# Transformer block with gated feed-forward, convolution, stick-breaking and forget-gate attention

A Trainium2 kernel in raw Bass, and a series of changes to it. Each change is traced through the code, then its result is given.

The kernel builds one instruction list per engine in `Queue` objects, and `run` replays each list inside its engine's block. Order between engines comes from tokens: `do` returns a semaphore and a count, and `wait` puts that count in front of a later instruction. Weights arrive through `stream`, are split into a high and a low part, and are consumed in order by `take`; matmuls write eight PSUM banks guarded by `open_bank` and `bank_free`. `weave` interleaves dense projections with attention steps: `scores1` writes scores to banks and softplus values to `sb_t`, `sticks` subtracts running sums and exponentiates, and `mix1` multiplies the weights with the values. Buffers in the arena share bytes by offset, so their live ranges must not overlap.

## The inputs

The reference program's inputs, by name, type and shape:

~~~text
x: float32 [1, 512, 1024]
c: float32 [1, 1024]
w_ada: float32 [1, 1024, 9216]
b_ada: float32 [1, 9216]
norm1_g: float32 [1, 1024]
ffn1_w_gu: float32 [1, 1024, 5632]
ffn1_w_down: float32 [1, 2816, 1024]
norm2_g: float32 [1, 1024]
w_mix_in: float32 [1, 1024, 5120]
b_merge: float32 [1, 2, 1024]
conv_w: float32 [1, 3, 512]
w_conv_out: float32 [1, 512, 1024]
w_attn_out: float32 [1, 512, 1024]
w_out: float32 [1, 1024, 1024]
norm3_g: float32 [1, 1024]
ffn2_w_gu: float32 [1, 1024, 5632]
ffn2_w_down: float32 [1, 2816, 1024]
final_g: float32 [1024]
p_2: float32 [1, 1, 512, 256]
norm_mix_g_2: float32 [1, 1024]
w_in_2: float32 [1, 1024, 7184]
b_f_2: float32 [1, 16]
gmlp_ln_g_2: float32 [1, 1024]
gmlp_ln_b_2: float32 [1, 1024]
gmlp_w_s_2: float32 [1, 8, 128, 128]
gmlp_b_s_2: float32 [1, 8, 128]
w_branch_a_2: float32 [1, 1024, 1024]
w_branch_b_2: float32 [1, 1024, 1024]
w_out_2: float32 [1, 1024, 1024]
norm_ffn_g_2: float32 [1, 1024]
w_up_2: float32 [1, 1024, 5632]
conv_w_2: float32 [1, 3, 5632]
conv_b_2: float32 [1, 5632]
w_down_2: float32 [1, 2816, 1024]
norm_ple_g_2: float32 [1, 1024]
w_ple_2: float32 [1, 256, 1024]
w_ple_gate_2: float32 [1, 1024, 1024]
norm_final_g_2: float32 [1024]
~~~

## The kernel

This version passes the check below. Parts that the changes do not touch are left out, as marked.

~~~python
from contextlib import ExitStack
import numpy as np
from concourse import mybir
ACT = mybir.ActivationFunctionType
ALU = mybir.AluOpType
F32 = mybir.dt.float32
F32R = mybir.dt.float32r
BF16 = mybir.dt.bfloat16
P = 128
T = 512
D = 1024
ND = D // P
NFF = 22
HALF = NFF // 2
NB = T // P
EPS = 1e-6
KB = 1024
SQRT, LOG_EXP, SILU = 3, 6, 18
N_RAW = 4
N_MORE = 14
N_SPLIT = 6
VEC = {}
NVEC = 0
# ... lines 24 to 32 left out
    def __init__(self, handle):
        self.handle = handle
        self.n = 0
    def bump(self, by):
        self.n += by
        return (self, self.n)
class Queue:
    def __init__(self, sem):
        self.sem = sem
        self.prog = []
        self.seen = {}
    def wait(self, *tokens):
        for sem, value in tokens:
            if self.seen.get(id(sem), 0) < value:
                self.seen[id(sem)] = value
                self.prog.append((None, sem.handle, value))
    def do(self, fn, sig=True):
        if not sig:
            self.prog.append((fn, None, 0))
            return None
        self.prog.append((fn, self.sem.handle, 1))
        return self.sem.bump(1)
    def dma(self, fn, sem):
        self.prog.append((fn, sem.handle, 16))
        return sem.bump(16)
    def run(self, engine):
        for fn, handle, value in self.prog:
            if fn is None:
                engine.wait_ge(handle, value)
            else:
                ins = fn(engine)
                if handle is not None:
                    ins.then_inc(handle, value)
class Tile:
    def __init__(self, name, hi, lo, tok_h, tok_l, slot):
        self.name, self.hi, self.lo = name, hi, lo
        self.tok_h, self.tok_l, self.slot = tok_h, tok_l, slot
class Pair:
    def __init__(self, hi, lo, n):
        self.hi, self.lo = hi, lo
        self.tok_h = [[None, None] for _ in range(n)]
        self.tok_l = [[None, None] for _ in range(n)]
    def set(self, k, th, tl):
        self.tok_h[k] = [th, th]
        self.tok_l[k] = [tl, tl]
MIX1 = (8, 4, 0, 14, 18, 9, 5, 1, 15, 19, 10, 6, 2, 11, 7, 3, 24, 25, 26, 27, 28, 29)
MIX2 = (4, 18, 26, 19, 27, 5, 20, 28, 21, 29, 22, 30, 0, 23, 31, 1, 2, 3, 6, 7)
FULL = slice(0, T)
HALVES = (slice(0, T // 2), slice(T // 2, T))
def block_kernel(nc, io):
    ctx = ExitStack()
    base = (nc.sbuf_base + 63) // 64 * 64
    def sb(name, shape, dt, at):
        return nc.alloc_sbuf_tensor_at(name, shape, dt, offset=base + at)
    def semaphore(name):
        return Sem(ctx.enter_context(nc.semaphore(name)))
# ... lines 89 to 136 left out
    def ar(name, shape, dt, kb):
        return sb(name, shape, dt, arena + int(kb * KB))
# ... lines 139 to 153 left out
    ff_a = [ar(f"ff_a{i}", [P, T], F32, 50 + 2 * i) for i in range(3)]
    ff_c = [ar(f"ff_c{i}", [P, T], F32, 56 + 2 * i) for i in range(3)]
    qs_t = [[ar(f"qs{s}{p}", [P, T], F32R, 10 * s + 2 * p) for p in range(2)] for s in range(2)]
    ks_t = [[ar(f"ks{s}{p}", [P, T], F32R, 10 * s + 4 + 2 * p) for p in range(2)] for s in range(2)]
    kl_t = [ar(f"kl{s}", [P, T], F32R, 10 * s + 8) for s in range(2)]
    v_a = ar("v_a", [P, NB, T], F32, 20)
    oa_f = ar("oa_f", [P, 4, T], F32, 28)
    oa_hi = ar("oa_hi", [P, 4, T], F32R, 12)
    oa_lo = ar("oa_lo", [P, 4, T], F32R, 28)
    yc_hi = ar("yc_hi", [P, 4, T], F32R, 0)
    yc_lo = ar("yc_lo", [P, 4, T], F32R, 36)
    yc_f = ar("yc_f", [P, 4, T], F32, 36)
    ga_t = [ar(f"ga_t{d}", [P, T], F32, 44 + 2 * d if d < 6 else 2 * d - 4) for d in range(ND)]
    yb_t = ar("yb_t", [P, ND, T], F32, 56)
    ma_hi = ar("ma_hi", [P, ND, T], F32R, 12)
    ma_lo = ar("ma_lo", [P, ND, T], F32R, 28)
    sg_a = [ar(f"sg_a{i}", [P, T], F32, 72 + 2 * i) for i in range(2)]
    sb_t = [ar(f"sb_t{i}", [P, 1536], F32, 56 + 6 * i) for i in range(2)]
    sp_hi = ar("sp_hi", [P, 1536], F32R, 68)
    sp_lo = ar("sp_lo", [P, 1536], F32R, 74)
    cv_v = ar("cv_v", [P, T + 2], F32, 80)
    cv_y = ar("cv_y", [P, T], F32, 82.5)
    v_b = [ar(f"v_b{i}", [P, NB, T], F32, (64, 20)[i]) for i in range(2)]
    ob_f = ar("ob_f", [P, ND, T], F32, 32)
# ... lines 178 to 201 left out
    bank = [ctx.enter_context(nc.psum_tensor(f"bank{i}", [P, T], F32)) for i in range(8)]
    bank_free = [[] for _ in range(8)]
    ncs = nc.dram_tensor("ncs_scratch", [16, T], F32, kind="Internal").ap()
    ple_d = nc.dram_tensor("ple_scratch", [P, ND, T], F32, kind="Internal").ap()
    e_d = nc.dram_tensor("e_scratch", [P, ND, P], F32, kind="Internal").ap()
    sp = Queue(None)
    pe = Queue(semaphore("s_pe"))
    act = Queue(semaphore("s_act"))
    dve = Queue(semaphore("s_dve"))
    pool = Queue(semaphore("s_pool"))
    def mm(out, lhsT, rhs, start, stop, sig=False):
        return pe.do(lambda e: e.matmul(out, lhsT, rhs, start=start, stop=stop, skip_group_check=True), sig)
    def tr(out, in_, sig=False):
        return pe.do(lambda e: e.transpose(out, in_, ident[:, :]), sig)
    def actv(out, in_, func, **kw):
        return act.do(lambda e: e.activation(out, in_, func, **kw))
    def tt(out, a, b, op, q=dve):
        return q.do(lambda e: e.tensor_tensor(out, a, b, op))
    def stt(out, a, s, b, op0, op1):
        return dve.do(lambda e: e.scalar_tensor_tensor(out, a, s, b, op0, op1))
    def ts(out, a, s1, s2, op0, op1=None):
        if op1 is None:
            return dve.do(lambda e: e.tensor_scalar(out, a, s1, s2, op0=op0))
        return dve.do(lambda e: e.tensor_scalar(out, a, s1, s2, op0=op0, op1=op1))
    def recip(out, a):
        return dve.do(lambda e: e.reciprocal(out, a))
    def fill(q, ap, value):
        return q.do(lambda e: e.memset(ap, value))
    def copy(out, a):
        return dve.do(lambda e: e.tensor_copy(out, a))
    def table(i):
        act.do(lambda e: e.add_instruction(mybir.InstLoadActFuncSet(
            name=nc.get_next_instruction_name(), engine=mybir.EngineType.Activation, ins=[], outs=[],
            act_func_set_id=i)), sig=False)
    def f32(ap):
        return ap.bitcast(F32)
    def vec(name, i):
        c = VEC[name] + i
        return vecs[:, c:c + 1]
    def split_to(hi, lo, src, tok, free=(), q=dve):
        act.wait(tok, *free)
        th = actv(hi, src, ACT.Copy)
        q.wait(tok, th)
        tl = tt(lo, src, f32(hi), ALU.subtract, q)
        return th, tl
    stream = []
    raw_sem = [semaphore(f"s_raw{i}") for i in range(N_RAW + N_MORE)]
    raw_free = [[] for _ in range(N_RAW)]
    def raw_slot(i):
        if i < N_MORE:
            return raw_more[i], (raw_sem[N_RAW + i], 16), []
        i -= N_MORE
        return w_raw[i % N_RAW], (raw_sem[i % N_RAW], 16 * (i // N_RAW + 1)), raw_free[i % N_RAW]
# ... lines 255 to 257 left out
    mod_tok = {}
    def weight(name, src, n=1024):
        stream.append(("w", name, src, n))
    def ada(col):
        stream.append(("a", col, io["w_ada"][col], D))
    def load_next():
# ... lines 264 to 272 left out
    def prep_next(q=dve):
# ... lines 274 to 293 left out
        if st["load"] < st["prep"] + N_RAW:
            load_next()
    def pump():
        while st["prep"] < len(stream) and st["prep"] != st["hold"]:
            if stream[st["prep"]][0] == "w" and split_free[st["split"] % N_SPLIT] is None:
                return
            prep_next()
    def take(name):
        if st["take"] >= len(ready):
            pump()
        t = ready[st["take"]]
        st["take"] += 1
        assert t.name == name, (t.name, name)
        return t
    def release(tile, tok):
        split_free[tile.slot] = [tok]
    class Banks:
        def __init__(self, ids):
            self.ids, self.i = ids, 0
        def next(self):
            b = self.ids[self.i % len(self.ids)]
            self.i += 1
            return b
    def open_bank(b):
        pe.wait(*bank_free[b])
        bank_free[b] = None
    def one(b, piece, part, rhs, half, start, stop):
        kc, tile, col = piece
        c = FULL if half is None else HALVES[half]
        w = (tile.lo if part == 1 else tile.hi)[:, col:col + P]
        x = (rhs.lo if part == 2 else rhs.hi)[:, kc, c]
        toks = (rhs.tok_l if part == 2 else rhs.tok_h)[kc]
        pe.wait(tile.tok_l if part == 1 else tile.tok_h)
        pe.wait(*(toks if half is None else toks[half:half + 1]))
        return mm(bank[b][:, c], w, x, start, stop, sig=stop)
    def single(b, pieces, rhs, half=None, tail=0):
# ... lines 330 to 336 left out
        def __init__(self, outs, rhs):
            self.outs, self.rhs = outs, rhs
            for b, _ in outs:
                open_bank(b)
# ... lines 341 to 349 left out
    def finish(gen):
        t = None
        for t in gen:
            pass
        return t
    def chunks(tile, n=ND, col=0):
        return [(k, tile, col + P * k) for k in range(n)]
    def dense(names, rhs, banks, evac):
        for i, name in names:
            t = take(name)
            b = banks.next()
            for tok in single(b, chunks(t), rhs):
                yield
            release(t, tok)
            evac(i, b, tok)
            pump()
    def natural(names, lhs, banks, evac):
        bs = [banks.next() for _ in range(NB)]
        for b in bs:
            open_bank(b)
        toks = [None] * NB
        for j, name in enumerate(names):
            tile = take(name)
            for x in range(2):
                k = 2 * j + x
                for i, b in enumerate(bs):
                    for part in (0, 2, 1):
                        w = (tile.lo if part == 2 else tile.hi)[:, T * x:T * (x + 1)]
                        a = (lhs.lo if part == 1 else lhs.hi)[:, k, P * i:P * (i + 1)]
                        pe.wait(tile.tok_l if part == 2 else tile.tok_h)
                        pe.wait(*(lhs.tok_l if part == 1 else lhs.tok_h)[k])
                        end = part == 1 and x == 1 and (i == NB - 1 or j == len(names) - 1)
                        t = mm(bank[b][:, :], a, w, k == 0 and part == 0, k == 2 * len(names) - 1 and part == 1,
                               sig=end)
                        if end:
                            toks[i] = t
                        yield
            release(tile, t)
            if j < len(names) - 1:
                pump()
        for i, (b, tok) in enumerate(zip(bs, toks)):
            evac(i, b, tok)
        pump()
    def drain(gen):
        for _ in gen:
            pass
    def weave(main, steps, per, skip=0):
        due = float(skip)
        alive = True
        for s in [[]] + steps:
            for f in s:
                f()
            while alive and due >= 1:
                due -= 1
                try:
                    next(main)
                except StopIteration:
                    alive = False
            due += per
        drain(main)
# ... lines 410 to 412 left out
    ssq_free = [[], []]
    def stat(d, half=None, fold=False, adder=pool):
        hs = (0, 1) if half is None else (half,)
        c = FULL if half is None else HALVES[half]
# ... lines 417 to 419 left out
        for x in range(2 if fold else 1):
# ... lines 421 to 434 left out
            for h in hs:
                ssq_last[x][h] = t
                sq_free[x][s][h] = [t]
    def sums(half, fold=False):
        out = bank[6 + half]
        open_bank(6 + half)
        pe.wait(set_tok)
        group = [(ssq[0], ones, 0)]
        if fold:
            group += [(ssq[1], ones, 2), (ssq[0], eps, 2)]
        for x in range(2 if fold else 1):
            pe.wait(ssq_last[x][half])
        for i in range(2):
            c = 256 * half + P * i
# ... lines 449 to 453 left out
        return t
    def inverse(half, tok, fold=False):
        b = 6 + half
        c = slice(2 * half, 2 * half + 2)
# ... lines 458 to 466 left out
        return t2 if fold else t, t
    def spread(half, col, toks, start):
        b = 6 + half
        pe.wait(id_tok, *toks)
        for i in range(2):
            w = col[:, 2 * half + i:2 * half + i + 1].to_broadcast([P, P])
            t = mm(bank[b][:, P * i:P * (i + 1)], w, ident[:, :], start and i == 0, True, sig=i == 1)
        return t
    class Normed:
        def __init__(self, u, half, inv_tok, gain, shift, free):
            self.u, self.half, self.gain, self.shift = u, half, gain, shift
            self.inv_tok, self.free = inv_tok, free
            self.n = 0
# ... lines 480 to 500 left out
        def low(self, d):
            c, s = HALVES[self.half], d % 4
            x, hi = u0[s][:, :], f32(self.u.hi[:, d, c])
            dve.wait(self.u.tok_h[d][self.half], *self.free)
            if self.shift:
                t = stt(self.u.lo[:, d, c], x, self.shift(d), hi, ALU.add, ALU.subtract)
# ... lines 507 to 511 left out
    u_free = [[], []]
    def last_halves(last, rhs, banks, evac, fold=False):
        table(SQRT)
        for d, pieces, _ in last:
# ... lines 516 to 530 left out
        def some(n):
            for _ in range(n):
                next(gen, None)
# ... lines 534 to 539 left out
        return it, ends
    def boundary(last, rhs, banks, evac, gain, shift, names, fold=False):
        it, ends = last_halves(last, rhs, banks, evac, fold)
        u = Pair(u_hi, u_lo, ND)
# ... lines 544 to 605 left out
    def ffn_tiles(tag, w_gu, w_dn, first=0, between=lambda: None):
        for h in range(2):
            for m in range(HALF * h, HALF * (h + 1)):
                if m >= first:
                    weight(f"{tag}g{m}", io[w_gu][m])
                    weight(f"{tag}u{m}", io[w_gu][NFF + m])
                between()
            for d in range(ND):
                weight(f"{tag}d{h}{d}a", io[w_dn][d, h, :, 0:768], 768)
                weight(f"{tag}d{h}{d}b", io[w_dn][d, h, :, 768:1408], 640)
                between()
# ... lines 617 to 652 left out
    def last_dense(names, rhs, banks, evac):
# ... lines 654 to 664 left out
        return [(6 + i, chunks(t), (t,)) for i, t in enumerate(tiles)]
    def residual(d, b, tok, half, col=None):
        c = FULL if half is None else HALVES[half]
        dve.wait(tok, *(h_tok[d] if half is None else h_tok[d][half:half + 1]))
# ... lines 669 to 677 left out
    def evac_queries(c, b, tok, scale):
        s = c % 2
        act.wait(tok, *slot_free[s])
        for p in range(2):
            own = slice(64 * p, 64 * p + 64)
            t = actv(qs_t[s][p][own, :], bank[b][own, :], ACT.Copy, scale=scale)
        dve.wait(t)
        for p in range(2):
            own, other = slice(64 * p, 64 * p + 64), slice(64 - 64 * p, 128 - 64 * p)
            t = stt(qs_t[s][p][other, :], bank[b][own, :], scale, f32(qs_t[s][p][own, :]), ALU.mult, ALU.subtract)
        bank_free[b] = [t]
        qk_tok["q", c] = t
    def evac_keys(c, b, tok):
        s = c % 2
        act.wait(tok, *slot_free[s])
        for p in range(2):
            own = slice(64 * p, 64 * p + 64)
            t = actv(ks_t[s][p][own, :], bank[b][own, :], ACT.Copy)
        dve.wait(t)
        for p in range(2):
            own = slice(64 * p, 64 * p + 64)
            t = tt(kl_t[s][own, :], bank[b][own, :], f32(ks_t[s][p][own, :]), ALU.subtract)
        bank_free[b] = [t]
        for p in range(2):
            own, other = slice(64 * p, 64 * p + 64), slice(64 - 64 * p, 128 - 64 * p)
            t = copy(ks_t[s][p][other, :], ks_t[s][p][own, :])
        qk_tok["k", c] = t
    def score(out, c, p, queries, keys, keys_on_rows, start, stop=False, sig=False):
        s, own = c % 2, slice(64 * p, 64 * p + 64)
        pe.wait(qk_tok["q", c], qk_tok["k", c])
        q, k = qs_t[s][p][:, queries], ks_t[s][p][:, keys]
        mm(out, *((k, q) if keys_on_rows else (q, k)), start, False)
        q, k = qs_t[s][p][own, queries], kl_t[s][own, keys]
        return mm(out, *((k, q) if keys_on_rows else (q, k)), False, stop, sig=sig)
    def mod_col(s, n, d):
        return (3 * s + n) * ND + d
# ... lines 714 to 716 left out
    def some_ada():
        if ada_left:
            ada(ada_left.pop(0))
    weight("pt", io["pt"])
    weight("ple0", io["w_ple"][0])
    weight("ple1", io["w_ple"][1])
    st["hold"] = len(stream)
    first_outs = ("g0", "u0", "g1", "u1", "g2", "u2")
    for i, c in enumerate(first_cols):
        ada(c)
        if i in (1, 3, 5):
            for x in first_outs[i - 1:i + 1]:
                weight("1" + x, io["w_gu_1"][(NFF if x[0] == "u" else 0) + int(x[1])])
    ffn_tiles("1", "w_gu_1", "w_dn_1", first=3, between=some_ada)
    for j in (12, 16, 13, 17):
        weight(f"m{j}", io["w_mix"][j])
    for k in range(4):
        weight(f"mv{k}", io["w_mix_v"][k])
    for j in MIX1 + (30, 31):
        weight(f"m{j}", io["w_mix"][j])
        if not 12 <= j < 20:
            some_ada()
    for j in range(4):
        weight(f"co{j}", io["w_co"][j])
    for j in range(4):
        weight(f"ao{j}", io["w_ao"][j])
    for j in range(32, 40):
        weight(f"m{j}", io["w_mix"][j])
    for j in range(ND):
        weight(f"wo{j}", io["w_o1"][j])
    assert not ada_left
    ffn_tiles("2", "w_gu_2", "w_dn_2")
    for j in (16, 24, 17, 25):
        weight(f"n{j}", io["w_in"][j])
    weight("nf", io["w_f"], 128)
    for x in range(2):
        for k in range(4):
            weight(f"nz{x}{k}", io["w_in_z"][x, k])
    for x in range(2):
        for k in range(4):
            weight(f"nv{x}{k}", io["w_in_v"][x, k])
    for j in MIX2:
        weight(f"n{j}", io["w_in"][j])
    for j in range(8):
        weight(f"ng{j}", io["w_in_g"][j])
    for j in range(8):
        weight(f"ba{j}", io["w_ba"][j])
    for j in range(8):
        weight(f"bb{j}", io["w_bb"][j])
    for j in range(8, 16):
        weight(f"ng{j}", io["w_in_g"][j])
    for j in range(8):
        weight(f"xo{j}", io["w_o2"][j])
# ... lines 770 to 773 left out
    def load(q, dst, src, *waits):
        q.wait(*waits)
        s = semaphore(f"s_in{len(in_sems)}")
        in_sems.append(s)
        return q.dma(lambda e: e.dma_start(dst, src), s)
# ... lines 779 to 843 left out
    open_bank(7)
    pe.wait(set_tok, ssq_last[0][0])
    for i in range(NB):
        t = mm(bank[7][:, i:i + 1], ssq[0][:, P * i:P * (i + 1)], ones[:, :], i == 0, True, sig=i == NB - 1)
# ... lines 848 to 854 left out
    open_bank(6)
    pe.wait(id_tok, t)
    for i in range(NB):
        it = mm(bank[6][:, P * i:P * (i + 1)], inv[:, i:i + 1].to_broadcast([P, P]), ident[:, :], i == 0, True, sig=i == NB - 1)
# ... lines 859 to 881 left out
    N_DVE = 3
    def first_high(d):
        tg = gain_of(0, d)
        x = u0_full[d % 2][:, :]
        dve.wait(tg, it, *uf[d % 2])
        tx = stt(x, hres[:, d, :], gmul[:, d:d + 1], bank[6][:, :], ALU.mult, ALU.mult)
        bank_free[6] = [tx]
# ... lines 889 to 893 left out
        return tx, actv(u_hi[:, d, :], x, ACT.Copy)
    def first_low(d, tx, th):
        x, hi = u0_full[d % 2][:, :], f32(u_hi[:, d, :])
        q = dve if d < N_DVE else pool
        q.wait(tx, th)
        if d < N_DVE:
            tl = stt(u_lo[:, d, :], x, shifts(0)(d), hi, ALU.add, ALU.subtract)
# ... lines 901 to 939 left out
    def gate_half(s, x):
# ... lines 941 to 944 left out
        dve.wait(t)
    def ff_evac(s, x, fold=False):
        def evac(h, d, b, tok, half=None):
            if h == 0 and d == 0:
                gate_half(s, x)
            residual(d, b, tok, half, gres[:, ND * x + d:ND * x + d + 1])
            if h == 1:
                stat(d, half, fold)
        return evac, lambda d, b, tok, half: evac(1, d, b, tok, half)
    pool.wait(*ple_tok, ahead[0])
    s_ple = semaphore("s_ple")
# ... lines 956 to 963 left out
    def constant_mask():
        dve.wait(ct["ws"])
        ct["ws"] = fill(dve, ws_s[64:128, :, 0:64], 0.0)
        t = fill(pool, negtri[:, :], -1.0)
# ... lines 968 to 973 left out
    def constant(x):
        b = 6 + x
        open_bank(b)
        pe.wait(ct["ws"], ct["lnb"], ct["bs"], set_tok)
        for i in range(4):
            g = 4 * x + i
# ... lines 980 to 986 left out
    def constants():
        constant(0)
        pool.wait(constant(1))
        s_e = semaphore("s_e")
        ct["e"] = pool.dma(lambda e: e.dma_start(e_d, e_s[:, :, :]), s_e)
    evac, evac_h = ff_evac(0, 0)
    last, a = ffn("1", u, bs, toks, banks, swiglu, evac,
                  {3: [constant_loads], 5: [constant_mask], 7: [constants]})
    act.wait(ct["e"])
    dve.wait(ct["e"])
    u, bs, toks = boundary(last, a, banks, evac_h, gains(1), shifts(1), ["m12", "m16", "m13", "m17"])
    for c in range(2):
# ... lines 999 to 1001 left out
    def evac_rows(dst, toks):
        def evac(i, b, tok):
            src = bank[b][:, :].rearrange("p (g c) -> p g c", c=P)
            if i % 2 == 0:
                act.wait(tok)
                t = actv(dst(i), src, ACT.Copy)
            else:
                dve.wait(tok)
                t = copy(dst(i), src)
            toks[i] = t
            bank_free[b] = [t]
        return evac
    v_tok = [None] * NB
    drain(natural([f"mv{k}" for k in range(4)], u, Banks([b for b in range(8) if b not in bs][:4]),
                  evac_rows(lambda i: v_a[:, i, :].rearrange("p (g c) -> p g c", c=P), v_tok)))
    pad_tok = fill(dve, cv_v[:, 0:2], 0.0)
    yc = Pair(yc_hi, yc_lo, 4)
    yc_tok = [None] * 4
    cv = {"y_free": []}
    def evac_conv(i, b, tok):
        c, x = divmod(i, 3)
        if x == 0:
            act.wait(tok, *cv["y_free"])
            cv["x"] = actv(cv_v[:, 2:T + 2], bank[b][:, :], ACT.Copy)
            bank_free[b] = [cv["x"]]
        elif x == 1:
            dve.wait(tok, cv["x"], pad_tok)
            t = tt(cv_v[:, 2:T + 2], cv_v[:, 2:T + 2], bank[b][:, :], ALU.mult)
            bank_free[b] = [t]
            act.wait(t, *cv["y_free"])
            t = actv(cv_y[:, :], cv_v[:, 2:T + 2], ACT.Copy, scale=vec("conv_w", 8 + c))
            for k in (1, 0):
                dve.wait(t)
                t = stt(cv_y[:, :], cv_v[:, k:k + T], vec("conv_w", 4 * k + c), cv_y[:, :], ALU.mult, ALU.add)
            cv["y"] = t
        else:
            dve.wait(tok, cv["y"])
            t = tt(yc_f[:, c, :], cv_y[:, :], bank[b][:, :], ALU.mult)
            bank_free[b] = [t]
            yc_tok[c] = t
            cv["y_free"] = [t]
    g_tok = [None] * 16
    def evac_ga(i, b, tok):
        act.wait(tok)
        g_tok[i] = actv(ga_t[i][:, :], bank[b][:, :], ACT.Identity, bias=vec("b_merge", i))
        bank_free[b] = [g_tok[i]]
    banks = Banks([0, 1, 2, 3])
    A0, A1, A2, AO = 4, 5, 6, 7
    COL = {0: (A0, 0, 0), 1: (A1, 0, 512), 3: (A1, 384, 896), 2: (A2, 0, 1024)}
    GROUPS = ((A1, 512, 512, (1, 3)), (A2, 1024, 256, (2,)), (A0, 0, 512, (0,)))
    hd = {"t_free": [[], []], "p_free": []}
    oa = Pair(oa_hi, oa_lo, 4)
    scored = [0]
    def scores1(h):
        c, p = h // 2, h % 2
        x = sb_t[h % 2]
        z = {}
        for b, o, w, js in GROUPS:
            open_bank(b)
            for j in js:
                col = COL[j][1]
                z[b] = score(bank[b][:, col:col + T - P * j], c, p, slice(P * j, T), slice(P * j, P * (j + 1)),
                             True, j == js[0], True, sig=j == js[-1])
        if p:
            slot_free[c % 2] = [z[A0]]
            scored[0] = c + 1
        for b, o, w, js in GROUPS:
            dve.wait(z[b], *hd["t_free"][h % 2])
            z[b] = ts(x[:, o:o + w], bank[b][:, 0:w], 30.0, None, ALU.min)
        for b, o, w, js in GROUPS:
            act.wait(z[b])
            t = actv(x[:, o:o + w], x[:, o:o + w], ACT.Exp)
            act.wait(t)
            z[b] = actv(x[:, o:o + w], x[:, o:o + w], ACT.Ln, bias=ones[:, :])
        for b, o, w, js in GROUPS:
            dve.wait(z[b])
            t = tt(x[:, o:o + w], bank[b][:, 0:w], x[:, o:o + w], ALU.max)
            pool.wait(t)
            for j in js:
                y = x[:, COL[j][2]:COL[j][2] + P]
                z[j] = pool.do(lambda e, y=y: e.affine_select(y, y, [[1, P]], ALU.is_gt, 0.0, base=0,
                                                              channel_multiplier=-1))
        dve.wait(z[2], z[3])
        copy(x[:, 1280:1408], x[:, 1024:1152])
        z["s"] = tt(x[:, 1408:1536], x[:, 1152:1280], x[:, 896:1024], ALU.add)
        hd["sp"] = {}
        for o, w, toks in ((512, 512, (z[1], z[3])), (1024, 512, (z[2], z["s"])), (0, 512, (z[0],))):
            dve.wait(*toks)
            act.wait(*toks, *hd["p_free"])
            th = actv(sp_hi[:, o:o + w], x[:, o:o + w], ACT.Copy)
            dve.wait(th, *hd["p_free"])
            tl = tt(sp_lo[:, o:o + w], x[:, o:o + w], f32(sp_hi[:, o:o + w]), ALU.subtract)
            hd["sp"][o] = (th, tl)
        hd["s3"] = z[3]
    def sticks(h):
        x = sb_t[h % 2]
        pe.wait(cst_tok, mask1_tok, set_tok)
        def minus(b, to, w, o, m):
            for part in (0, 1):
                pe.wait(hd["sp"][o // 512 * 512][part])
                mm(bank[b][:, to:to + w], m[:, :], (sp_hi, sp_lo)[part][:, o:o + w], False, True)
        done = {}
        minus(A1, 0, 512, 512, negtri_r)
        minus(A1, 128, 256, 1280, negone_r)
        minus(A2, 0, 256, 1024, negtri_r)
        pe.wait(hd["s3"])
        mm(bank[A2][:, 128:256], negone[:, :], x[:, 896:1024], False, True)
        for j in (1, 3, 2):
            b, col, _ = COL[j]
            done[b] = mm(bank[b][:, col:col + P], ident_b[:, :], mask1_b[:, :], False, True, sig=j != 1)
        minus(A0, 0, 512, 0, negtri_r)
        minus(A0, 128, 384, 512, negone_r)
        minus(A0, 256, 256, 1280, negone_r)
        done[A0] = mm(bank[A0][:, 0:P], ident_b[:, :], mask1_b[:, :], False, True, sig=True)
        hd["p_free"] = [done[A0]]
        toks = {}
        for b, o, w, js in GROUPS:
            act.wait(done[b])
            t = actv(x[:, o:o + w], bank[b][:, 0:w], ACT.Exp)
            bank_free[b] = [t]
            for j in js:
                toks[j] = t
        hd["a", h] = toks
    def mix1(c):
        open_bank(AO)
        for j in range(NB):
            s, w = COL[j][2], T - P * j
            pe.wait(v_tok[j])
            for p in range(2):
                h = 2 * c + p
                pe.wait(hd["a", h][j])
                t = mm(bank[AO][64 * p:64 * p + 64, P * j:T], v_a[:, j, 64 * h:64 * h + 64], sb_t[p][:, s:s + w],
                       j == 0, j == NB - 1, sig=j == NB - 1 and p == 1)
        hd["t_free"] = [[t], [t]]
        dve.wait(t)
        oa_tok[c] = copy(oa_f[:, c, :], bank[AO][:, :])
        bank_free[AO] = [oa_tok[c]]
    oa_tok = [None] * 4
    steps = []
    STICKS_AT = 14
    for h in range(8):
        s = [[] for _ in range(20)]
        s[0].append(lambda h=h: scores1(h))
        if h and h % 2 == 0:
            s[0].insert(0, lambda h=h: mix1(h // 2 - 1))
        s[STICKS_AT].append(lambda h=h: sticks(h))
        steps += s
    steps += [[lambda: mix1(3)]]
    def evac_mix1(j, b, tok):
        if j < 12:
            evac_conv(3 * (j % 4) + 2 - j // 4, b, tok)
        elif j < 20:
            c = j % 4
            assert scored[0] > c - 2
            evac_queries(c, b, tok, 0.125) if j < 16 else evac_keys(c, b, tok)
        else:
            evac_ga(j - 24, b, tok)
    table(LOG_EXP)
    weave(dense([(j, f"m{j}") for j in MIX1], u, banks, evac_mix1), steps, len(MIX1) * 24 / len(steps))
    for c in range(4):
        yc.set(c, *split_to(yc_hi[:, c, :], yc_lo[:, c, :], yc_f[:, c, :], yc_tok[c]))
    for c in range(4):
        th, tl = split_to(oa_hi[:, c, :], oa_lo[:, c, :], oa_f[:, c, :], oa_tok[c])
        oa.set(c, th, tl)
    drain(dense([(j, f"m{j}") for j in (30, 31)], u, banks, evac_mix1))
    banks = Banks([0, 1, 2, 3, 4, 5, 6, 7])
    for i in range(8):
        act.wait(g_tok[i])
        g_tok[i] = actv(ga_t[i][:, :], ga_t[i][:, :], ACT.Sigmoid)
    def paired(names, rhs, banks, evac):
        for i, name in enumerate(names):
            t = take(name)
            for x in range(2):
                b = banks.next()
                tok = finish(single(b, chunks(t, 4, 512 * x), rhs, tail=1))
                if x:
                    release(t, tok)
                evac(2 * i + x, b, tok)
            pump()
    m_tok = [None] * ND
    def evac_ya(d, b, tok):
        dve.wait(tok, g_tok[d])
        m_tok[d] = tt(ga_t[d][:, :], bank[b][:, :], ga_t[d][:, :], ALU.mult)
        bank_free[b] = [m_tok[d]]
    y_tok = [None] * ND
    def evac_yb(d, b, tok):
        act.wait(tok)
        y_tok[d] = actv(yb_t[:, d, :], bank[b][:, :], ACT.Copy)
        bank_free[b] = [y_tok[d]]
    def merging(gate, bias, y, m, merged):
        def evac(d, b, tok):
            s = d % 2
            act.wait(tok, *gate_free[s])
            t = actv(gate[s][:, :], bank[b][:, :], ACT.Sigmoid, **bias(d))
            bank_free[b] = [t]
            dve.wait(t, y_tok[d])
            t = tt(gate[s][:, :], gate[s][:, :], y(d), ALU.mult)
            dve.wait(t, m_tok[d])
            t = tt(gate[s][:, :], gate[s][:, :], m(d), ALU.add)
            th, tl = split_to(merged.hi[:, d, :], merged.lo[:, d, :], gate[s][:, :], t)
            merged.set(d, th, tl)
            gate_free[s] = [th, tl]
            if d == ND - 1:
                u_free[:] = [[tok], [tok]]
# ... lines 1206 to 1216 left out
    def evac_wo(d, b, tok, half=None):
        residual(d, b, tok, half, mod[:, mod_col(1, 2, d):mod_col(1, 2, d) + 1])
        stat(d, half)
# ... lines 1220 to 1223 left out
    t = tt(gfold[:, :], vecs[:, VEC["final_g"]:VEC["final_g"] + ND],
           vecs[:, VEC["norm_mix_g_2"]:VEC["norm_mix_g_2"] + ND], ALU.mult)
    dve.wait(t)
    u, bs, toks = boundary(last, a, banks, evac_h, lambda d: gfold[:, d:d + 1], None,
                           ["n16", "n24", "n17", "n25"], fold=True)
    its = []
    for h in range(2):
        open_bank(6 + h)
        its.append(spread(h, inv, [], True))
    vb_tok = [[None] * NB for _ in range(2)]
    slot_free[:] = [[], []]
    for c in range(2):
        evac_queries(c, bs[2 * c], toks[2 * c], -0.125)
        evac_keys(c, bs[2 * c + 1], toks[2 * c + 1])
    def final(h):
        dve.wait(its[h])
        for d in range(ND):
            c = HALVES[h]
            h_tok[d][h] = stt(hres[:, d, c], hres[:, d, c], vec("final_g", d), bank[6 + h][:, 0:256],
                              ALU.mult, ALU.mult)
        bank_free[6 + h] = [h_tok[ND - 1][h]]
    pump()
    final(0)
    rest = [b for b in banks.ids if b not in bs]
    tf = take("nf")
    b = rest[0]
    open_bank(b)
    n = 0
    for part in (0, 1, 2):
        for k in range(ND):
            w = (tf.lo if part == 1 else tf.hi)[:, 16 * k:16 * k + 16]
            x = (u.lo if part == 2 else u.hi)[:, k, :]
            pe.wait(tf.tok_l if part == 1 else tf.tok_h)
            t = mm(bank[b][0:16, :], w, x, n == 0, n == 23, sig=n == 23)
            n += 1
    release(tf, t)
    pump()
    act.wait(t, ct["bf"])
    f_tok = actv(f_x[:, :], bank[b][0:16, :], ACT.Identity, bias=b_f[:, :])
    bank_free[b] = [f_tok]
    final(1)
    zv_tok = [None] * NB
    def evac_zv(x):
        def evac(i, b, tok):
            act.wait(tok)
            zv_tok[i] = actv(zv[:, 4 * x:4 * x + 4, i, :], bank[b][:, :].rearrange("p (g c) -> p g c", c=P),
                             ACT.Gelu_apprx_tanh)
            bank_free[b] = [zv_tok[i]]
            o, s = bnst[:, i, 6 * x:6 * x + 6], zv[:, 4 * x:4 * x + 4, i, :]
            dve.wait(zv_tok[i])
            t = dve.do(lambda e: e.bn_stats(o, s))
            if x:
                dve.wait(t)
                o2, s2 = bnmv[:, i, :], bnst[:, i, :]
                zv_tok[i] = dve.do(lambda e: e.bn_aggr(o2, s2))
        return evac
    ids = [rest[1:] + bs[:3], rest[:1] + bs[3:] + [6, 7]]
    for x in range(2):
        drain(natural([f"nz{x}{k}" for k in range(4)], u, Banks(ids[x]), evac_zv(x)))
    act.wait(*zv_tok)
    t = actv(bnrt[:, :].unsqueeze(2), bnmv[:, :, 1:2], ACT.Sqrt, bias=eps[:, :])
    dve.wait(t)
    t = recip(bnrs[:, :], bnrt[:, :])
    dve.wait(t)
    xh_tok = [ts(zv[:, :, i, :], zv[:, :, i, :], bnmv[:, i, 0:1], bnrs[:, i:i + 1], ALU.subtract, ALU.mult)
              for i in range(NB)]
    dve.wait(f_tok)
    t = ts(f_x[:, :], f_x[:, :], -1.0, None, ALU.mult)
    dve.wait(t)
    t = ts(f_t[:, :], f_x[:, :], 30.0, None, ALU.min)
    act.wait(t)
    t = actv(f_t[:, :], f_t[:, :], ACT.Exp)
    act.wait(t)
    t = actv(f_t[:, :], f_t[:, :], ACT.Ln, bias=ones[0:16, :])
    dve.wait(t)
    t = tt(f_t[:, :], f_t[:, :], f_x[:, :], ALU.max)
    dve.wait(t)
    t = dve.do(lambda e: e.tensor_tensor_scan(f_c[:, :], ones[0:16, 0:1].to_broadcast([16, T]), f_t[:, :], 0.0,
                                              ALU.mult, ALU.subtract))
    pool.wait(t)
    s_ncs = semaphore("s_ncs")
    ncs_tok = pool.dma(lambda e: e.dma_start(ncs, f_c[:, :]), s_ncs)
    c_sem = [semaphore(f"s_cum{i}") for i in range(4)]
    fx = {"c_free": [[] for _ in range(4)], "p_free": [[], []], "t_free": [[], []]}
    cum_tok = {}
    def load_cum(h):
        s = h % 4
        pool.wait(ncs_tok, *fx["c_free"][s])
        cum_tok[h] = pool.dma(lambda e: e.dma_start(at_c[s][:, :], ncs[h:h + 1, :].to_broadcast([P, T])), c_sem[s])
    for h in range(4):
        load_cum(h)
    def value_b(x, banks):
        return natural([f"nv{x}{k}" for k in range(4)], u, banks,
                       evac_rows(lambda i: v_b[x][:, i, :].rearrange("p (g c) -> p g c", c=P), vb_tok[x]))
    for x in range(2):
        drain(value_b(x, Banks(ids[x])))
    banks = Banks([0, 1, 2, 3])
    S_B, T_B, O_B = (4, 5), 6, 7
    ob_tok = [None] * ND
    zu_tok = [None] * ND
    fx["scored"], fx["held"] = 0, []
    def fox_scores(n):
        c, i, p = n // 8, n % 8 // 2, n % 2
        h = 2 * c + p
        w = P * (i + 1)
        b = S_B[p]
        open_bank(b)
        pe.wait(cst_tok, mask_tok)
        score(bank[b][:, 0:w], c, p, slice(P * i, w), slice(0, w), False, True)
        t = mm(bank[b][:, w - P:w], ident_b[:, :], mask_b[:, :], False, True, sig=True)
        last = i == NB - 1 and p == 1
# ... lines 1335 to 1358 left out
    def fox_turn(n):
        i, p = n % 8 // 2, n % 2
        open_bank(T_B)
        pe.wait(fx["e", n], id_tok)
        for j in range(i + 1):
            t = tr(bank[T_B][:, P * j:P * (j + 1)], at_p[p][:, P * j:P * (j + 1)], sig=j == i)
# ... lines 1365 to 1370 left out
    def fox_mix(n):
# ... lines 1372 to 1375 left out
        for p in range(2):
            pe.wait(fx["t", n - 1 + p])
        for j in range(i + 1):
            pe.wait(vt[j])
            for p in range(2):
                f = P * (c % 4) + 64 * p
                t = mm(bank[O_B][64 * p:64 * p + 64, P * i:P * (i + 1)], v[:, j, f:f + 64],
                       at_pt[i % 2][p][:, j, :], i == 0 and j == 0, j == i, sig=j == i and p == 1)
        fx["t_free"][i % 2] = [t]
        if i == NB - 1:
            dve.wait(t)
            ob_tok[c] = copy(ob_f[:, c, :], bank[O_B][:, :])
            bank_free[O_B] = [ob_tok[c]]
            fx["mixed"] = c + 1, t
    fox_steps = []
    for n in range(64 + 4):
        s = []
        if 2 <= n < 66:
            s.append(lambda n=n: fox_turn(n - 2))
        if n < 64:
            s.append(lambda n=n: fox_scores(n))
        if n >= 5 and n % 2:
            s.append(lambda n=n: fox_mix(n - 4))
        fox_steps.append(s)
    def evac_mix2(j, b, tok):
        if j < 8:
            act.wait(tok)
# ... lines 1403 to 1407 left out
            bank_free[b] = [zu_tok[j]]
            return
        c = j % 8
        f = (lambda: evac_queries(c, b, tok, -0.125)) if j < 24 else (lambda: evac_keys(c, b, tok))
        if fx["scored"] > c - 2:
            f()
        else:
            fx["held"].append(f)
    table(LOG_EXP)
    weave(dense([(j, f"n{j}") for j in MIX2], u, banks, evac_mix2), fox_steps, len(MIX2) * 24 / 68)
    ws_tok = load(pool, ws[:, :, :], io["ws"], *fx["t_free"][1])
    e_tok = load(pool, e_t[:, :, :], e_d, ct["e"])
    dve.wait(ws_tok)
    ws_tok = fill(dve, ws[64:128, :, 0:64], 0.0)
    for g in range(ND):
        act.wait(zu_tok[g])
        zu_tok[g] = actv(zu[g][:, :], zu[g][:, :], ACT.Gelu_apprx_tanh)
    ga = Pair(ga_hi, ga_lo, ND)
    gate_tok = [None] * ND
    tmp_free = [[], [], []]
    def evac_gate2(i, b, tok):
        act.wait(tok, *(gating_end if i >= 4 else ()))
        gate_tok[i] = actv(m2[:, i, :], bank[b][:, :], ACT.Sigmoid)
        bank_free[b] = [gate_tok[i]]
    banks8 = Banks([4, 5, 6, 7])
    gating_end = []
    def gating(g):
        b = banks8.next()
        open_bank(b)
        for i in range(NB):
            pe.wait(xh_tok[i], ws_tok)
            t = mm(bank[b][:, P * i:P * (i + 1)], zv[:, g, i, :], ws[:, g, :], i == 0, True, sig=i == NB - 1)
        s = g % 3
# ... lines 1441 to 1465 left out
    def evac_bb(d, b, tok):
        act.wait(tok)
        y_tok[d] = actv(yb2[:, d, :], bank[b][:, :], ACT.Copy)
        bank_free[b] = [y_tok[d]]
# ... lines 1470 to 1474 left out
    def evac_xo(d, b, tok, half=None):
        residual(d, b, tok, half)
        stat(d, half)
# ... lines 1478 to 1480 left out
    def evac_ff3(h, d, b, tok, half=None):
        residual(d, b, tok, half)
        if h == 1:
            stat(d, half)
# ... lines 1485 to 1507 left out
    def squares():
        for x in later:
            stat(*x)
        later.clear()
# ... lines 1512 to 1528 left out
    def store(half, ds, q=dve):
        c = HALVES[half]
        for d in ds:
# ... lines 1532 to 1537 left out
            if d % 2:
                o_tok.append(load(sp, io["out"][:, d - 1:d + 1, c], out_t[:, d - 1:d + 1, c], t))
    def inv_copy(half, it):
        dve.wait(it)
        inv_tok.append(copy(inv_s[half][:, :], bank[6 + half][:, 0:256]))
    ends = []
# ... lines 1544 to 1568 left out
    store(1, (2, 3, 4, 5, 6, 7))
    sp.wait(ncs_tok, ple_st, ct["e"], *o_tok)
    with nc.Block() as block:
        @block.sync
        def _(e):
            sp.run(e)
        @block.tensor
        def _(e):
            pe.run(e)
        @block.vector
        def _(e):
            dve.run(e)
        @block.scalar
        def _(e):
            act.run(e)
        @block.gpsimd
        def _(e):
            pool.run(e)
def _layout(i):
    def tiles(w):
        k, n = w.shape
        return w.reshape(k // P, P, n // P, P).transpose(2, 1, 0, 3).reshape(n // P, P, k)
    def wide(w):
        k, n = w.shape
        return w.reshape(k // 256, 2, P, n // 512, 512).transpose(3, 0, 2, 1, 4).reshape(n // 512, k // 256, P, 1024)
    def down(w):
        return w.reshape(2, HALF, P, ND, P).transpose(3, 0, 2, 1, 4).reshape(ND, 2, P, HALF * P)
    def grouped(w, per):
        k, n = w.shape
        return (w.reshape(k // P, P, n // P // per, per, P).transpose(2, 1, 3, 0, 4)
                .reshape(n // P // per, P, per * k))
    def cols(v):
        return v.reshape(-1, P).T
# ... lines 1602 to 1636 left out
def build(nc, shapes):
    io = {k: nc.dram_tensor(f"in_{k}_dram", s, F32, kind="ExternalInput").ap() for k, s in shapes.items()}
    io["out"] = nc.dram_tensor("out_0_dram", (P, ND, T), F32, kind="ExternalOutput").ap()
    block_kernel(nc, io)
# ... lines 1641 to 1649 left out
~~~

## The check

Each version is built for the chip and then run in the instruction-level simulator with its race detector on. The run must end, and the outputs must be finite and agree with the reference within bounds. A version can fail by a data race (a PSUM bank conflict among them), a semaphore race, a deadlock, NaN or inf, wrong values, a read of memory that it has not written, or a refusal by the build. The simulator fills memory that was never written with NaN and refuses most reads of bytes that still belong to an earlier tile.

## Change 1, to the kernel above

~~~diff
--- before.py
+++ after.py
@@ -1104,8 +1104,7 @@
         minus(A1, 0, 512, 512, negtri_r)
         minus(A1, 128, 256, 1280, negone_r)
         minus(A2, 0, 256, 1024, negtri_r)
-        pe.wait(hd["s3"])
-        mm(bank[A2][:, 128:256], negone[:, :], x[:, 896:1024], False, True)
+        minus(A2, 128, 128, 896, negone_r)
         for j in (1, 3, 2):
             b, col, _ = COL[j]
             done[b] = mm(bank[b][:, col:col + P], ident_b[:, :], mask1_b[:, :], False, True, sig=j != 1)
~~~

The change replaces the A2 matmul of negone with x[:, 896:1024], and its wait on hd["s3"], by a minus call with negone_r over columns 896 to 1024 of sp_hi and sp_lo. Two things are to be checked: whether hd["sp"][512] covers the writes of those columns, and whether hd["p_free"] keeps sp_hi and sp_lo unchanged until the new matmuls have read them.

`scores1` splits columns 512 to 1023 as one group, after the tokens `z[1]` and `z[3]`; `z[3]` is the selection on columns 896 to 1023. It stores `(th, tl)` in `hd["sp"][512]`. In `minus`, `o` = 896 gives 896 // 512 * 512 = 512, so the high matmul waits for `th` and the low one for `tl`. Both parts therefore hold the masked softplus of key block 3, and their sum takes the place of `x[:, 896:1024]`. The target is still columns 128 to 255 of `A2`, and `negone_r` already serves the other cross terms.

`hd["p_free"]` is `[done[A0]]`, the last matmul of `sticks`, issued after the new pair. The Trainium skill's page "TensorE: Matmul & The Clock Gate" says that matmuls complete in program order, so this token covers both reads. The next `scores1` puts `*hd["p_free"]` before its writes of `sp_hi` and `sp_lo`. `done[A2]` also follows the pair, so `Exp` reads a finished bank.

Verdict: it passes the check.

Result: the version passed the check.

## Change 2, to the kernel above

~~~diff
--- before.py
+++ after.py
@@ -732,7 +732,7 @@
         weight(f"m{j}", io["w_mix"][j])
     for k in range(4):
         weight(f"mv{k}", io["w_mix_v"][k])
-    for j in MIX1 + (30, 31):
+    for j in MIX1 + (26, 27, 28, 29, 30, 31):
         weight(f"m{j}", io["w_mix"][j])
         if not 12 <= j < 20:
             some_ada()
@@ -748,10 +748,10 @@
     ffn_tiles("2", "w_gu_2", "w_dn_2")
     for j in (16, 24, 17, 25):
         weight(f"n{j}", io["w_in"][j])
-    weight("nf", io["w_f"], 128)
     for x in range(2):
         for k in range(4):
             weight(f"nz{x}{k}", io["w_in_z"][x, k])
+    weight("nf", io["w_f"], 128)
     for x in range(2):
         for k in range(4):
             weight(f"nv{x}{k}", io["w_in_v"][x, k])
@@ -1016,7 +1016,6 @@
                   evac_rows(lambda i: v_a[:, i, :].rearrange("p (g c) -> p g c", c=P), v_tok)))
     pad_tok = fill(dve, cv_v[:, 0:2], 0.0)
     yc = Pair(yc_hi, yc_lo, 4)
-    yc_tok = [None] * 4
     cv = {"y_free": []}
     def evac_conv(i, b, tok):
         c, x = divmod(i, 3)
@@ -1036,10 +1035,11 @@
             cv["y"] = t
         else:
             dve.wait(tok, cv["y"])
-            t = tt(yc_f[:, c, :], cv_y[:, :], bank[b][:, :], ALU.mult)
+            t = tt(cv_y[:, :], cv_y[:, :], bank[b][:, :], ALU.mult)
             bank_free[b] = [t]
-            yc_tok[c] = t
-            cv["y_free"] = [t]
+            th, tl = split_to(yc_hi[:, c, :], yc_lo[:, c, :], cv_y[:, :], t)
+            yc.set(c, th, tl)
+            cv["y_free"] = [th, tl]
     g_tok = [None] * 16
     def evac_ga(i, b, tok):
         act.wait(tok)
@@ -1138,15 +1138,12 @@
         bank_free[AO] = [oa_tok[c]]
     oa_tok = [None] * 4
     steps = []
-    STICKS_AT = 14
     for h in range(8):
-        s = [[] for _ in range(20)]
-        s[0].append(lambda h=h: scores1(h))
+        s = [lambda h=h: scores1(h)]
         if h and h % 2 == 0:
-            s[0].insert(0, lambda h=h: mix1(h // 2 - 1))
-        s[STICKS_AT].append(lambda h=h: sticks(h))
-        steps += s
-    steps += [[lambda: mix1(3)]]
+            s.insert(0, lambda h=h: mix1(h // 2 - 1))
+        steps += [s, [], [], [lambda h=h: sticks(h)], []]
+    steps.append([lambda: mix1(3)])
     def evac_mix1(j, b, tok):
         if j < 12:
             evac_conv(3 * (j % 4) + 2 - j // 4, b, tok)
@@ -1157,13 +1154,11 @@
         else:
             evac_ga(j - 24, b, tok)
     table(LOG_EXP)
-    weave(dense([(j, f"m{j}") for j in MIX1], u, banks, evac_mix1), steps, len(MIX1) * 24 / len(steps))
-    for c in range(4):
-        yc.set(c, *split_to(yc_hi[:, c, :], yc_lo[:, c, :], yc_f[:, c, :], yc_tok[c]))
+    weave(dense([(j, f"m{j}") for j in MIX1], u, banks, evac_mix1), steps, len(MIX1) * 24 / 41)
     for c in range(4):
         th, tl = split_to(oa_hi[:, c, :], oa_lo[:, c, :], oa_f[:, c, :], oa_tok[c])
         oa.set(c, th, tl)
-    drain(dense([(j, f"m{j}") for j in (30, 31)], u, banks, evac_mix1))
+    drain(dense([(j, f"m{j}") for j in range(26, 32)], u, banks, evac_mix1))
     banks = Banks([0, 1, 2, 3, 4, 5, 6, 7])
     for i in range(8):
         act.wait(g_tok[i])
@@ -1235,33 +1230,14 @@
     for c in range(2):
         evac_queries(c, bs[2 * c], toks[2 * c], -0.125)
         evac_keys(c, bs[2 * c + 1], toks[2 * c + 1])
-    def final(h):
-        dve.wait(its[h])
+    for h, it in enumerate(its):
+        dve.wait(it)
         for d in range(ND):
             c = HALVES[h]
             h_tok[d][h] = stt(hres[:, d, c], hres[:, d, c], vec("final_g", d), bank[6 + h][:, 0:256],
                               ALU.mult, ALU.mult)
         bank_free[6 + h] = [h_tok[ND - 1][h]]
     pump()
-    final(0)
-    rest = [b for b in banks.ids if b not in bs]
-    tf = take("nf")
-    b = rest[0]
-    open_bank(b)
-    n = 0
-    for part in (0, 1, 2):
-        for k in range(ND):
-            w = (tf.lo if part == 1 else tf.hi)[:, 16 * k:16 * k + 16]
-            x = (u.lo if part == 2 else u.hi)[:, k, :]
-            pe.wait(tf.tok_l if part == 1 else tf.tok_h)
-            t = mm(bank[b][0:16, :], w, x, n == 0, n == 23, sig=n == 23)
-            n += 1
-    release(tf, t)
-    pump()
-    act.wait(t, ct["bf"])
-    f_tok = actv(f_x[:, :], bank[b][0:16, :], ACT.Identity, bias=b_f[:, :])
-    bank_free[b] = [f_tok]
-    final(1)
     zv_tok = [None] * NB
     def evac_zv(x):
         def evac(i, b, tok):
@@ -1277,9 +1253,9 @@
                 o2, s2 = bnmv[:, i, :], bnst[:, i, :]
                 zv_tok[i] = dve.do(lambda e: e.bn_aggr(o2, s2))
         return evac
-    ids = [rest[1:] + bs[:3], rest[:1] + bs[3:] + [6, 7]]
+    rest = [b for b in banks.ids if b not in bs]
     for x in range(2):
-        drain(natural([f"nz{x}{k}" for k in range(4)], u, Banks(ids[x]), evac_zv(x)))
+        drain(natural([f"nz{x}{k}" for k in range(4)], u, Banks((rest + bs[:2], bs[2:] + [6, 7])[x]), evac_zv(x)))
     act.wait(*zv_tok)
     t = actv(bnrt[:, :].unsqueeze(2), bnmv[:, :, 1:2], ACT.Sqrt, bias=eps[:, :])
     dve.wait(t)
@@ -1287,7 +1263,23 @@
     dve.wait(t)
     xh_tok = [ts(zv[:, :, i, :], zv[:, :, i, :], bnmv[:, i, 0:1], bnrs[:, i:i + 1], ALU.subtract, ALU.mult)
               for i in range(NB)]
-    dve.wait(f_tok)
+    tf = take("nf")
+    b = banks.next()
+    open_bank(b)
+    n = 0
+    for part in (0, 1, 2):
+        for k in range(ND):
+            w = (tf.lo if part == 1 else tf.hi)[:, 16 * k:16 * k + 16]
+            x = (u.lo if part == 2 else u.hi)[:, k, :]
+            pe.wait(tf.tok_l if part == 1 else tf.tok_h)
+            t = mm(bank[b][0:16, :], w, x, n == 0, n == 23, sig=n == 23)
+            n += 1
+    release(tf, t)
+    pump()
+    act.wait(t, ct["bf"])
+    t = actv(f_x[:, :], bank[b][0:16, :], ACT.Identity, bias=b_f[:, :])
+    bank_free[b] = [t]
+    dve.wait(t)
     t = ts(f_x[:, :], f_x[:, :], -1.0, None, ALU.mult)
     dve.wait(t)
     t = ts(f_t[:, :], f_x[:, :], 30.0, None, ALU.min)
@@ -1315,8 +1307,8 @@
     def value_b(x, banks):
         return natural([f"nv{x}{k}" for k in range(4)], u, banks,
                        evac_rows(lambda i: v_b[x][:, i, :].rearrange("p (g c) -> p g c", c=P), vb_tok[x]))
-    for x in range(2):
-        drain(value_b(x, Banks(ids[x])))
+    drain(value_b(0, Banks([0, 1, 2, 3])))
+    drain(value_b(1, Banks([4, 5, 6, 7])))
     banks = Banks([0, 1, 2, 3])
     S_B, T_B, O_B = (4, 5), 6, 7
     ob_tok = [None] * ND
~~~

The change splits the convolution output into yc_hi and yc_lo inside evac_conv, repeats m26 to m29 after the weave, shortens the steps, and moves nf behind nz. Two things are to be checked: whether the arena bytes of yc_hi and yc_lo hold no live qs_t, ks_t or other data when evac_conv writes them, and whether every take matches the order of stream.

`yc_hi` starts at arena offset 0 and takes 4 * 512 * 4 bytes, 8 KB. `qs_t[0][0]`, `qs_t[0][1]`, `ks_t[0][0]` and `ks_t[0][1]` take 2 KB each at offsets 0, 2, 4 and 6, the same bytes. `MIX1` begins 8, 4, 0, 14. For `m0`, `evac_conv(2)` has c = 0 and x = 2, and the new `split_to` makes ACT copy `cv_y` into `yc_hi[:, 0, :]`, which is `qs_t[0][0]`.

The next weight, `m14`, gives c = 2 and s = 0, so `evac_queries` writes `qs_t[0][0]`. Its waits are `tok` and `slot_free[0]`, which holds `z[A0]`; both are PE tokens, and neither names `th`. ACT thus writes the same bytes twice with no token between, and the second write replaces convolution output that `yc.set` has declared ready. `yc_lo` lies at 36, in the bytes of the unused `yc_f`.

The takes agree with `stream`: `m26` to `m31` follow `MIX1` on both sides, and `nf` follows `nz` on both. The overlap decides.

Verdict: it fails with a data race.

Result: the version failed with a data race.

~~~text
RaceCondition: Single-core race (core 0)
WRITE(qs00_141) without proper synchronization with prior op WRITE(yc_hi_155) which is Activation instruction #232, but this WRITE is only synchronized with Activation instructions through #231.
Prior Instruction I-16355 : ACT Activation wait:S[s_dve]>=331 out=[dt.float32r@yc_hi_155_set:[[2048, 128], [1, 512]]] in=[dt.float32@cv_y_176_set:[[512, 128], [1, 512]], 0, 1, 0] func=ActivationFunctionType.Copy  update:S[s_act]++1
Current Instruction I-16360 : ACT Activation wait:S[s_pe]>=105 out=[dt.float32r@qs00_141_set:[[512, 64], [1, 512]]] in=[dt.float32@bank3_set:[[512, 64], [1, 512]], 0, 0.125, 0] func=ActivationFunctionType.Copy  update:S[s_act]++1
~~~

## Change 3, to the kernel above

~~~diff
--- before.py
+++ after.py
@@ -1138,15 +1138,15 @@
         bank_free[AO] = [oa_tok[c]]
     oa_tok = [None] * 4
     steps = []
-    STICKS_AT = 14
+    MIX_AT, STICKS_AT = 0, 13
     for h in range(8):
         s = [[] for _ in range(20)]
         s[0].append(lambda h=h: scores1(h))
         if h and h % 2 == 0:
-            s[0].insert(0, lambda h=h: mix1(h // 2 - 1))
+            s[MIX_AT].append(lambda h=h: mix1(h // 2 - 1))
         s[STICKS_AT].append(lambda h=h: sticks(h))
         steps += s
-    steps += [[lambda: mix1(3)]]
+    steps += [[]] * MIX_AT + [[lambda: mix1(3)]]
     def evac_mix1(j, b, tok):
         if j < 12:
             evac_conv(3 * (j % 4) + 2 - j // 4, b, tok)
@@ -1235,15 +1235,14 @@
     for c in range(2):
         evac_queries(c, bs[2 * c], toks[2 * c], -0.125)
         evac_keys(c, bs[2 * c + 1], toks[2 * c + 1])
-    def final(h):
-        dve.wait(its[h])
+    for h, it in enumerate(its):
+        dve.wait(it)
         for d in range(ND):
             c = HALVES[h]
             h_tok[d][h] = stt(hres[:, d, c], hres[:, d, c], vec("final_g", d), bank[6 + h][:, 0:256],
                               ALU.mult, ALU.mult)
         bank_free[6 + h] = [h_tok[ND - 1][h]]
     pump()
-    final(0)
     rest = [b for b in banks.ids if b not in bs]
     tf = take("nf")
     b = rest[0]
@@ -1258,10 +1257,7 @@
             n += 1
     release(tf, t)
     pump()
-    act.wait(t, ct["bf"])
-    f_tok = actv(f_x[:, :], bank[b][0:16, :], ACT.Identity, bias=b_f[:, :])
-    bank_free[b] = [f_tok]
-    final(1)
+    f_end = t
     zv_tok = [None] * NB
     def evac_zv(x):
         def evac(i, b, tok):
@@ -1277,9 +1273,8 @@
                 o2, s2 = bnmv[:, i, :], bnst[:, i, :]
                 zv_tok[i] = dve.do(lambda e: e.bn_aggr(o2, s2))
         return evac
-    ids = [rest[1:] + bs[:3], rest[:1] + bs[3:] + [6, 7]]
     for x in range(2):
-        drain(natural([f"nz{x}{k}" for k in range(4)], u, Banks(ids[x]), evac_zv(x)))
+        drain(natural([f"nz{x}{k}" for k in range(4)], u, Banks((rest[1:] + bs[:3], bs[3:] + [6, 7] + rest[1:])[x]), evac_zv(x)))
     act.wait(*zv_tok)
     t = actv(bnrt[:, :].unsqueeze(2), bnmv[:, :, 1:2], ACT.Sqrt, bias=eps[:, :])
     dve.wait(t)
@@ -1287,7 +1282,11 @@
     dve.wait(t)
     xh_tok = [ts(zv[:, :, i, :], zv[:, :, i, :], bnmv[:, i, 0:1], bnrs[:, i:i + 1], ALU.subtract, ALU.mult)
               for i in range(NB)]
-    dve.wait(f_tok)
+    t, b = f_end, rest[0]
+    act.wait(t, ct["bf"])
+    t = actv(f_x[:, :], bank[b][0:16, :], ACT.Identity, bias=b_f[:, :])
+    bank_free[b] = [t]
+    dve.wait(t)
     t = ts(f_x[:, :], f_x[:, :], -1.0, None, ALU.mult)
     dve.wait(t)
     t = ts(f_t[:, :], f_x[:, :], 30.0, None, ALU.min)
@@ -1315,8 +1314,8 @@
     def value_b(x, banks):
         return natural([f"nv{x}{k}" for k in range(4)], u, banks,
                        evac_rows(lambda i: v_b[x][:, i, :].rearrange("p (g c) -> p g c", c=P), vb_tok[x]))
-    for x in range(2):
-        drain(value_b(x, Banks(ids[x])))
+    drain(value_b(0, Banks([0, 1, 2, 3])))
+    drain(value_b(1, Banks([4, 5, 6, 7])))
     banks = Banks([0, 1, 2, 3])
     S_B, T_B, O_B = (4, 5), 6, 7
     ob_tok = [None] * ND
~~~

The change queues mix1 after scores1 within a step, moves sticks one step earlier, merges the final loops, and delays the f_x evacuation past the nz work. Two things are to be checked: whether hd["t_free"] holds scores1's writes of sb_t until mix1 has read the previous heads, and whether bank rest[0] stays unopened by others until actv has read it into f_x.

With `MIX_AT` = 0 the list `s[0]` at h = 2 holds `scores1(2)` first and `mix1(0)` appended after it. `scores1(2)` uses `sb_t[0]`, whose weights of head 0 `mix1(0)` has yet to read. The guard is `dve.wait(z[b], *hd["t_free"][h % 2])`, and `hd["t_free"]` starts as `[[], []]`. Only `mix1` fills it, so while `scores1(2)` is being queued the entry is empty.

What remains is `z[b]`, the token of head 2's score matmuls. These stand before `mix1(0)` on the PE queue, so the wait passes without any matmul of `mix1(0)` having finished. DVE then writes columns 512 to 1023 of `sb_t[0]` with `ALU.min`, while the j = 3 matmul for p = 0 reads columns 896 to 1023 unordered against it. `hd["a", 0]` only shows that head 0's weights were once written.

For bank `rest[0]`, `rest[1:]` omits it and `rest` excludes `bs`; `bank_free[b] = [t]` is set before `value_b` opens banks. The race on `sb_t[0]` stands.

Verdict: it fails with a data race.

Result: the version failed with a data race.

~~~text
RaceCondition: Single-core race (core 0)
WRITE(sb_t0_171) without proper synchronization with prior op READ(sb_t0_171) which is PE instruction #2181, but this WRITE is only synchronized with PE instructions through #2170.
Prior Instruction I-3574 :  PE Matmult out=[dt.float32@bank7_set+384:[[512, 64], [1, 128]]] in=[dt.float32@sb_t0_171_set+896:[[1536, 128], [1, 128]], dt.float32@v_a_151_set+1536:[[2048, 128], [1, 64]]] start_tensor_calc=False stop_tensor_calc=True tile_size=(128, 64) tile_position=(0, 0) 
[cut]
~~~
